# A change to a kernel

A Trainium2 kernel in Tile. Each change is traced through the code before it is run; then its result is given, and at the end why.

## The reference

~~~python
import numpy as np
def setup_inputs():
    batch, heads, seq, dim = 8, 12, 512, 64
    depth = int(np.log2(seq))
    return {
        "Q": np.random.randn(batch, heads, seq, dim).astype(np.float32),
        "K": np.random.randn(batch, heads, seq, dim).astype(np.float32),
        "V": np.random.randn(batch, heads, seq, dim).astype(np.float32),
    }
def reference(Q: np.ndarray, K: np.ndarray, V: np.ndarray) -> np.ndarray:
    batch, heads, seq, dim = Q.shape
    scale = 1.0 / np.sqrt(dim)
    mask = np.zeros((seq, seq))
    for i in range(seq):
        mask[i, i] = 1
        parent = i
        while parent > 0:
            parent = (parent - 1) // 2
            mask[i, parent] = 1
    scores = np.einsum('bhqd,bhkd->bhqk', Q, K) * scale
    scores = scores + (1 - mask) * (-1e9)
    weights = np.exp(scores - np.max(scores, axis=-1, keepdims=True))
    weights = weights / (np.sum(weights, axis=-1, keepdims=True) + 1e-10)
    return np.einsum('bhqk,bhkd->bhqd', weights, V).astype(np.float32)
import numpy as _np_drawn
_drawn = setup_inputs
def setup_inputs():
    _np_drawn.random.seed(105976188)
    return _drawn()
~~~

## The kernel

This version passes the check below.

~~~python
from contextlib import ExitStack
import numpy as np
import ml_dtypes
import concourse.bass as bass
import concourse.tile as tile
from concourse import bass_utils, mybir
from concourse._compat import with_exitstack
CODE = 2048.0
CODE_ROWS = 40
LOADED_ROWS = 48
NOUT = 10
BEHIND = 8
UNITS = (
    ("A", 3), ("B", 3), ("L", 3), ("L", 1), ("A", 0), ("B", 0),
    ("T", 3), ("T", 1), ("T", 0), ("T", 2),
    ("A", 1), ("B", 1), ("L", 0), ("L", 2), ("A", 2), ("B", 2),
)
ROWS = {"T": 0, "L": 32, "A": 64, "B": 96}
TOP = 6
TILE2 = (2, 10, 12, 0)
SELF = (2, 3, 2, 3)
ORDER = (2, 0, 3, 1)
PLACE = (1, 3, 0, 2)
KEY_SLOTS = ((3, 0), (1, 2))
def _nodes(u0):
    return np.concatenate(
        [4 * (ROWS[kind] + np.arange(32)) + t for kind, t in UNITS[u0:u0 + 4]]
    )
def _path(n):
    return [1.0 if c == "1" else -1.0 for c in bin(n + 1)[3:]]
def _mask_codes():
    k1 = np.zeros((64, 128), np.float32)
    q1 = np.zeros((64, 4, 4, 32), np.float32)
    k2 = np.zeros((64, 128), np.float32)
    q2 = np.zeros((64, 4, 4, 32), np.float32)
    def key(codes, row, bits, col, node):
        path = _path(node)
        assert len(path) <= bits
        codes[row:row + len(path), col] = np.array(path) * CODE
        codes[row + bits, col] = -len(path) * CODE
    def query(codes, row, bits, col, node):
        path = _path(node)[:bits]
        codes[(slice(row, row + len(path)),) + col] = path
        codes[(row + bits,) + col] = 1.0
    for c, node in enumerate(_nodes(TOP)):
        key(k1, 0, 7, c, node)
    for t in range(4):
        for c, node in enumerate(_nodes(TILE2[t])):
            key(k2, 10 * t, 9, c, node)
        for p in range(128):
            node = 4 * p + t
            col = (p % 4, PLACE[t], p // 4)
            query(q1, 0, 7, col, node)
            if p >= 32:
                query(q2, 10 * (SELF[t] if p < 64 else t), 9, col, node)
    return np.concatenate([k1, q1.reshape(64, -1), k2, q2.reshape(64, -1)], axis=1)
def _permutations():
    eye = np.eye(128, dtype=np.float32)
    blocks = []
    for block in (0, 1, 0, 2, 3):
        rows = [32 * h + 8 * block + c for c in range(8) for h in range(4)]
        blocks.append(eye[:, rows])
    return np.concatenate([eye] + blocks, axis=1)
@with_exitstack
def kernel_body(
    ctx: ExitStack,
    tc: tile.TileContext,
    Q: bass.AP,
    K: bass.AP,
    V: bass.AP,
    out: bass.AP,
):
    nc = tc.nc
    B, H, S, D = Q.shape
    P = nc.NUM_PARTITIONS
    assert S == 512 and D == 64 and P == 128 and (B * H) % 8 == 0
    scale = float(1.0 / np.sqrt(D))
    NH = B * H
    KB = 8
    GP = KB // 2
    NG = NH // KB
    NP = NG * GP
    fp32 = mybir.dt.float32
    bf16 = mybir.dt.bfloat16
    u32 = mybir.dt.uint32
    AF = mybir.ActivationFunctionType
    ALU = mybir.AluOpType
    Kc = K.rearrange("b h (p s) d -> (b h p) (s d)", s=16)
    Qc = Q.rearrange("b h (p s) d -> (b h p) (s d)", s=16)
    Vr = V.rearrange("b h (p t) d -> p (b h) (t d)", t=4)
    Or = out.rearrange("b h (p t) d -> p (b h) (t d)", t=4)
    perm_dram = nc.inline_tensor(_permutations().astype(ml_dtypes.bfloat16), name="tree_eye")
    code_dram = nc.inline_tensor(
        _mask_codes()[0:LOADED_ROWS].astype(ml_dtypes.bfloat16), name="tree_codes"
    )
    ctx.enter_context(tc.manual_schedule())
    consts = ctx.enter_context(tc.tile_pool(name="consts", bufs=1))
    loads = ctx.enter_context(tc.tile_pool(name="loads", bufs=3))
    beside = ctx.enter_context(tc.tile_pool(name="beside", bufs=2))
    work = ctx.enter_context(tc.tile_pool(name="work", bufs=2))
    etpool = ctx.enter_context(tc.tile_pool(name="etpool", bufs=3))
    small = ctx.enter_context(tc.tile_pool(name="small", bufs=4))
    opool = ctx.enter_context(tc.tile_pool(name="opool", bufs=NOUT))
    psS = ctx.enter_context(tc.tile_pool(name="psS", bufs=1, space=bass.MemoryType.PSUM))
    psT = ctx.enter_context(tc.tile_pool(name="psT", bufs=2, space=bass.MemoryType.PSUM))
    psO = ctx.enter_context(tc.tile_pool(name="psO", bufs=1, space=bass.MemoryType.PSUM))
    ptile = consts.tile([P, 288], bf16)
    codes = consts.tile([P, 1280], bf16)
    first = {name: opool.tile([P, 2, 16, D], fp32, name="of") for name in "KQ"}
    def first_load(eng, name, a):
        src = {"K": Kc, "Q": Qc}[name]
        return eng.dma_start(
            out=first[name][:, a, :, :].rearrange("p s d -> p (s d)"),
            in_=src[P * a:P * a + P, :],
        )
    first_load(nc.sync, "K", 0)
    first_load(nc.scalar, "K", 1)
    nc.sync.dma_start(out=ptile[:, :], in_=perm_dram.ap())
    first_load(nc.scalar, "Q", 1)
    first_load(nc.sync, "Q", 0)
    nc.sync.dma_start(out=codes[0:LOADED_ROWS, :], in_=code_dram.ap())
    eye = ptile[:, 0:128]
    def perm(start):
        return bass.AP(
            ptile.tensor, ptile[:, 128 + 32 * start:129 + 32 * start].offset,
            [list(ptile[:, :].ap[0]), [32 * (3 - start), 2], [1, 64]],
        )
    perms = (perm(1), perm(0))
    k1code = codes[:, 0:128]
    q1code = codes[:, 128:640]
    k2code = codes[:, 640:768]
    q2code = codes[:, 768:1280]
    idle = consts.tile([P, 512], bf16)
    nc.vector.memset(idle[:, :], 0.0)
    warm = small.tile([P, 1], fp32, name="warm")
    nc.vector.memset(warm[:, :], 0.0)
    nc.scalar.activation(out=warm[:, :], in_=warm[:, :], func=AF.Exp, scale=scale)
    NV = 3
    NE = 3
    vts, e2s = [], []
    for n in range(NE):
        e2_n = consts.tile([P, 2, 4, 128], bf16, name=f"e2_{n}")
        nc.vector.memset(e2_n[:, :, :, 0:32], 0.0)
        e2s.append(e2_n)
    for n in range(NV):
        vt_n = consts.tile([P, KB, 5, D + 2], bf16, name=f"vt{n}")
        nc.vector.memset(vt_n[:, :, :, D:D + 1], 1.0)
        vts.append(vt_n)
    ksts, qsts, vsts, kbs, qbs, kts, qts = {}, {}, {}, {}, {}, {}, {}
    pss, obs, ets, ofs = {}, {}, {}, {}
    def load_coarse(kept, name, src, g):
        kept[g] = loads.tile([P, 2, 16, D], bf16, name=name)
        rows = src[32 * KB * g:32 * KB * (g + 1), :]
        return nc.gpsimd.dma_start(
            out=kept[g][:, :, :, :].rearrange("p a s d -> p a (s d)"),
            in_=rows.rearrange("(a r) c -> r a c", a=2),
        )
    def load_k(g):
        return load_coarse(ksts, "kst", Kc, g)
    def load_q(g):
        return load_coarse(qsts, "qst", Qc, g)
    def load_v(g):
        vsts[g] = loads.tile([P, KB, 4, D], bf16, name="vst")
        return nc.gpsimd.dma_start(
            out=vsts[g][:, :, :, :].rearrange("p h t d -> p h (t d)"),
            in_=Vr[:, KB * g:KB * (g + 1), :],
        )
    def put_beside(copy, g, name, halves=(0, 2)):
        kept, out = {"K": (ksts, kbs), "Q": (qsts, qbs)}[name]
        if g not in out:
            out[g] = beside.tile([P, 16, 2, D], bf16, name=name + "b")
        lo, hi = halves
        dst = out[g][:, :, lo:hi, :].rearrange("p s a d -> p a s d")
        if g == 0:
            return copy(out=dst, in_=first[name][:, lo:hi, :, :])
        copy(out=dst, in_=kept[g][:, lo:hi, :, :])
    def spread(copy, g, part):
        vt, vst = vts[g % NV][:, :, :, :].bitcast(u32), vsts[g][:, :, :, :].bitcast(u32)
        w = D // 2
        if part < 4:
            tile0, slot, step = ((1, 3, -3), (1, 1, 1), (2, 0, 3), (2, 2, -1))[part]
            src = vst[32:64, :, slot, :]
            src = bass.AP(
                src.tensor, src.offset, [list(src.ap[0]), list(src.ap[1]), [step * w, 2], [1, w]]
            )
            dst = vt[32 * part:32 * part + 32, :, tile0:tile0 + 3:2, 0:w]
        elif part < 6:
            r = part - 4
            src = vst[64:128, :, 1 - r:4 - r:2, :]
            dst = vt[64 * r:64 * r + 64, :, 2 - r:5 - r:2, 0:w]
        else:
            j = part - 6
            src = vst[0:32, :, UNITS[TOP + j][1], :]
            dst = vt[32 * j:32 * j + 32, :, 0, 0:w]
        return copy(out=dst, in_=src)
    def transpose(g, j):
        if j < 2:
            ps = psT.tile([P, 8, 8, 4, 4], bf16, name="pt")
            for b, t in enumerate(KEY_SLOTS[j]):
                for k in range(4):
                    nc.tensor.transpose(
                        out=ps[:, 4 * b:4 * b + 4, :, k, :].rearrange("p u c h -> p (u c) h"),
                        in_=kbs[g][:, 4 * k + t, :, :].rearrange("p a d -> p (a d)"),
                        identity=perms[b],
                    )
        else:
            ps = psT.tile([P, 2, 4, 4, 32], bf16, name="pt")
            for kk in range(2):
                for t in range(4):
                    nc.tensor.transpose(
                        out=ps[:, kk, :, PLACE[t], :],
                        in_=qbs[g][:, 4 * (2 * (j - 2) + kk) + t, :, :].rearrange("p a d -> p (a d)"),
                        identity=eye,
                    )
        pss[g, j] = ps
    def evac(g, j):
        ps = pss.pop((g, j))
        if j < 2:
            if j == 0:
                kts[g] = work.tile([P, 16, 128], bf16, name="kt")
            src = ps[:, :, :, :, :].rearrange("p (x u) c k h -> p x u (c k h)", x=2)
            base = kts[g][:, :, :]
            def dst(first_unit, x, y):
                return bass.AP(
                    base.tensor, base[:, first_unit:first_unit + 1, :].offset,
                    [list(base.ap[0]), [128 * x, 2], [128 * y, 2], [1, 128]],
                )
            nc.vector.tensor_copy(out=dst((0, 10)[j], 4, 1), in_=src[:, :, 2:4, :])
            nc.vector.tensor_copy(out=dst((2, 3)[j], 6, 4), in_=src[:, :, 0:2, :])
        else:
            if j == 2:
                qts[g] = work.tile([P, 4, 4, 128], bf16, name="qt")
            nc.vector.tensor_copy(
                out=qts[g][:, 2 * (j - 2):2 * (j - 1), :, :].rearrange("p k h n -> p (k h n)"),
                in_=ps[:, :, :, :, :].rearrange("p k h t c -> p (k h t c)"),
            )
    def keys(i, a, u):
        g, x = divmod(i, GP)
        return kts[g][64 * a:64 * a + 64, :, :].rearrange("p u (j h) -> p (u j) h", h=4)[
            :, 32 * u:32 * u + 128, x
        ]
    def queries(i, a, lo, hi):
        g, x = divmod(i, GP)
        return qts[g][64 * a:64 * a + 64, :, x, lo // 4:hi // 4]
    def columns(whole, lo, hi):
        return whole.rearrange("p (k n) -> p k n", k=4)[:, :, lo // 4:hi // 4]
    def scores1(i):
        sp = psS.tile([P, 2, 512], fp32, name="s1")
        for a in range(2):
            rows = slice(64 * a, 64 * a + CODE_ROWS)
            nc.tensor.matmul(
                out=sp[:, a, :], lhsT=k1code[rows, :], rhs=q1code[rows, :], start=True, stop=False
            )
        for a in range(2):
            nc.tensor.matmul(
                out=columns(sp[:, a, :], 0, 512), lhsT=keys(i, a, TOP),
                rhs=queries(i, a, 0, 512), start=False, stop=True,
            )
        et = etpool.tile([P, 2, 4, 128], bf16, name="e1")
        nc.scalar.activation(
            out=et[:, :, :, :].rearrange("p a t (c k) -> p a (t c) k", k=4),
            in_=sp[:, :, :].rearrange("p a (k n) -> p a n k", k=4),
            func=AF.Exp, scale=scale,
        )
        ets[i] = et
    def scores2(i):
        sp = psS.tile([P, 2, 512], fp32, name="s2")
        for a in range(2):
            rows = slice(64 * a, 64 * a + CODE_ROWS)
            nc.tensor.matmul(
                out=columns(sp[:, a, :], 32, 512), lhsT=k2code[rows, :],
                rhs=columns(q2code[rows, :], 32, 512), start=True, stop=False,
            )
        for t, lo, hi in ((2, 32, 192), (0, 192, 256), (3, 288, 448), (1, 448, 512)):
            for a in range(2):
                nc.tensor.matmul(
                    out=columns(sp[:, a, :], lo, hi), lhsT=keys(i, a, TILE2[t]),
                    rhs=queries(i, a, lo, hi), start=False, stop=t == 1,
                )
        e2 = e2s[i % NE]
        src = sp[:, :, :].rearrange("p a (k t c) -> p a t c k", k=4, t=4)
        for a in range(2):
            nc.scalar.activation(
                out=e2[:, a, :, 32:128].rearrange("p t (c k) -> p t c k", k=4),
                in_=src[:, a, :, 8:32, :], func=AF.Exp, scale=scale,
            )
    def values(i):
        g, x = divmod(i, GP)
        if i < NP - 1:
            obs[i] = ob = psO.tile([P, 2, 512], fp32, name="ob")
        else:
            obs[i] = ob = psS.tile([P, 2, 512], fp32, name="s1")
        e1, e2, vt = ets.pop(i), e2s[i % NE], vts[g % NV]
        def product(e, a, t, tile_v, lo=0, hi=128, **flags):
            nc.tensor.matmul(
                out=ob[lo:hi, a, 65 * t:65 * t + 65],
                lhsT=e[:, a, PLACE[t], lo:hi],
                rhs=vt[:, GP * a + x, tile_v, 0:D + 1],
                **flags,
            )
        def halves(a):
            for t in (0, 1):
                product(e2, a, t, 1 + SELF[t], 0, 64, start=False, stop=t == 1)
                product(e2, a, t, 1 + t, 64, 128, start=False, stop=t == 1)
        for a in range(2):
            for t in range(4):
                product(e1, a, t, 0, start=t == 0, stop=False)
            for t in (2, 3):
                product(e2, a, t, 1 + t, start=False, stop=False)
            if i == NP - 1:
                halves(a)
        if i < NP - 1:
            for a in range(2):
                halves(a)
    def norm(i):
        g, x = divmod(i, GP)
        if x == 0:
            ofs[g] = opool.tile([P, 2, GP, 4, D], fp32, name="of")
        o4 = obs.pop(i)[:, :, 0:260].rearrange("p a (t c) -> p a t c", c=D + 1)
        rec = small.tile([P, 2, 4, 1], fp32, name="rec")
        for a, n in ((0, 2),) if i < NP - 1 else ((0, 1), (1, 1)):
            nc.vector.reciprocal(out=rec[:, a:a + n, :, :], in_=o4[:, a:a + n, :, D:D + 1])
            nc.vector.tensor_tensor(
                out=ofs[g][:, a:a + n, x, :, :],
                in0=o4[:, a:a + n, :, 0:D],
                in1=rec[:, a:a + n, :, :].to_broadcast([P, n, 4, D]),
                op=ALU.mult,
            )
    def store(eng, g, a):
        h = KB * g + GP * a
        return eng.dma_start(
            out=Or[:, h:h + GP, :],
            in_=ofs[g][:, a, :, :, :].rearrange("p h t d -> p h (t d)"),
        )
    def store_pair(eng, i, a=0, n=2):
        g, x = divmod(i, GP)
        h = KB * g + GP * a + x
        return eng.dma_start(
            out=Or[:, h:h + GP * (n - 1) + 1:GP, :],
            in_=ofs[g][:, a:a + n, x, :, :].rearrange("p h t d -> p h (t d)"),
        )
    def spread_all(copy, g, parts):
        for part in parts:
            spread(copy, g, part)
    def pool_program():
        yield -1, load_v, 0
        for g in (1, 2):
            yield -1, load_k, g
            yield -1, load_q, g
            yield -1, load_v, g
        yield -1, load_k, 3
        yield -1, load_q, 3
        yield -1, spread_pool, 0
        stored = 0
        for g in range(1, NG):
            yield 4 * g - 8, beside_q, g
            yield 4 * g - 8, spread_pool, g
            if g + 2 < NG:
                yield 4 * g - 3, load_v, g + 2
            if g + 3 < NG:
                yield 4 * g - 3, load_k, g + 3
                yield 4 * g - 3, load_q, g + 3
            while stored < g + 3 - BEHIND:
                for a in range(2):
                    yield 4 * stored + 5, store, (stored, a)
                stored += 1
        for g in range(stored, NG - 1):
            for a in range(2):
                yield 4 * g + 5, store, (g, a)
        for x in range(3):
            yield NP - 3 + x, store_pair, NP - 4 + x
    def beside_q(g):
        put_beside(nc.gpsimd.tensor_copy, g, "Q")
    POOL_PARTS = (6, 7, 8, 9, 4, 5)
    VECTOR_PARTS = (0, 1, 2, 3)
    def spread_pool(g):
        spread_all(nc.gpsimd.tensor_copy, g, POOL_PARTS if g else ())
    program = list(pool_program())
    def pool(i):
        while program and program[0][0] <= i:
            _, f, g = program.pop(0)
            if f is store:
                f(nc.gpsimd, *g)
            elif f is store_pair:
                f(nc.gpsimd, g)
            else:
                f(g)
    def spin(name, n):
        pool, tile_name = (psS, "s1") if name == "s1" else (psO, "ob")
        tile = pool.tile([P, 2, 512], fp32, name=tile_name)
        for _ in range(n):
            nc.tensor.matmul(
                out=tile[:, 0, :], lhsT=idle[:, 0:128], rhs=idle[:, :], start=True, stop=True
            )
    def turn_of(g, j):
        early = {1: (2, 3, 3, 3), 2: (5, 6, 7, 7), 3: (9, 10, 11, 11), 4: (12, 13, 14, 15)}
        return early[g][j] if g in early else 4 * (g - 1) + j
    def beside_turn(g):
        return {1: 1, 2: 4, 3: 8, 4: 11}.get(g, 4 * (g - 1) - 1)
    def spread_turns(g):
        return {0: (0, 0, 0, 0), 1: (4, 4, 4, 4)}.get(g, tuple(4 * g - 3 + n for n in range(4)))
    pool(-1)
    spin("s1", 12)
    for lo, copy in ((0, nc.vector.tensor_copy), (1, nc.scalar.copy)):
        put_beside(copy, 0, "K", (lo, lo + 1))
    for lo, copy in ((1, nc.scalar.copy), (0, nc.vector.tensor_copy)):
        put_beside(copy, 0, "Q", (lo, lo + 1))
    nc.scalar.copy(out=codes[64:64 + CODE_ROWS, :], in_=codes[0:CODE_ROWS, :])
    for j in range(4):
        transpose(0, j)
        evac(0, j)
    for i in range(NP + 1):
        if i < NP:
            scores1(i)
            scores2(i)
        steps = [(g, j) for g in range(1, NG) for j in range(4) if turn_of(g, j) == i]
        for n, (g, j) in enumerate(steps):
            transpose(g, j)
            evac(g, j)
            if n == 0 and i >= 1:
                values(i - 1)
                norm(i - 1)
        if not steps and i >= 1:
            values(i - 1)
            norm(i - 1)
        if i == 0:
            spread_all(nc.scalar.copy, 0, (4, 5))
            spread_all(nc.vector.tensor_copy, 0, (6, 7, 8, 9, 0, 1, 2, 3))
        for g in range(1, NG):
            for part, turn in zip(VECTOR_PARTS, spread_turns(g)):
                if turn == i:
                    spread(nc.vector.tensor_copy, g, part)
            if beside_turn(g) == i:
                put_beside(nc.vector.tensor_copy, g, "K")
        pool(i)
    assert not program
    store_pair(nc.sync, NP - 1, 0, 1)
    store_pair(nc.scalar, NP - 1, 1, 1)
_INS = ['Q', 'K', 'V']
_OUTS = [((8, 12, 512, 64), 'float32')]
def kernel(**inputs):
    import numpy as _np
    import concourse.bacc as _bacc
    import concourse.tile as _tile
    from concourse import mybir as _mybir
    from concourse.bass_utils import run_bass_kernel_spmd as _run
    nc = _bacc.Bacc("TRN2", target_bir_lowering=False, num_devices=1)
    arrays, args = {}, []
    for name in _INS:
        a = _np.ascontiguousarray(inputs[name])
        if a.dtype.kind in "iu":
            a = a.astype(_np.int64)
        arrays[f"in_{name}_dram"] = a
        args.append(nc.dram_tensor(f"in_{name}_dram", a.shape, _mybir.dt.from_np(a.dtype), kind="ExternalInput").ap())
    for i, (shape, dtype) in enumerate(_OUTS):
        dt = _mybir.dt.from_np(_np.dtype(dtype))
        args.append(nc.dram_tensor(f"out_{i}_dram", shape, dt, kind="ExternalOutput").ap())
    with _tile.TileContext(nc) as tc:
        kernel_body(tc, *args)
    r = _run(nc, [arrays], core_ids=[0])
    got = tuple(r.results[0][f"out_{i}_dram"] for i in range(len(_OUTS)))
    return got[0]
~~~

## The check

Each version is built for the chip and then run in the instruction-level simulator with its race detector on. The run must end, and the outputs must be finite and agree with the reference within bounds. A version can fail by a data race, a semaphore race, a deadlock, NaN or inf, wrong values, a read of memory that it has not written, or a refusal by the build. The simulator fills memory that was never written with NaN and refuses most reads of bytes that still belong to an earlier tile. Tile gives a tile its slot at its first write; tiles of one tag take their slots in the order in which the code first writes them, while other ready work may be reordered; a deadlock over slots is found when the kernel is built.

## Change 1, to the kernel above

~~~diff
--- before.py
+++ after.py
@@ -96,7 +96,6 @@
     ctx.enter_context(tc.manual_schedule())
     consts = ctx.enter_context(tc.tile_pool(name="consts", bufs=1))
     loads = ctx.enter_context(tc.tile_pool(name="loads", bufs=3))
-    beside = ctx.enter_context(tc.tile_pool(name="beside", bufs=2))
     work = ctx.enter_context(tc.tile_pool(name="work", bufs=2))
     etpool = ctx.enter_context(tc.tile_pool(name="etpool", bufs=3))
     small = ctx.enter_context(tc.tile_pool(name="small", bufs=4))
@@ -146,7 +145,7 @@
         vt_n = consts.tile([P, KB, 5, D + 2], bf16, name=f"vt{n}")
         nc.vector.memset(vt_n[:, :, :, D:D + 1], 1.0)
         vts.append(vt_n)
-    ksts, qsts, vsts, kbs, qbs, kts, qts = {}, {}, {}, {}, {}, {}, {}
+    ksts, qsts, vsts, kts, qts = {}, {}, {}, {}, {}
     pss, obs, ets, ofs = {}, {}, {}, {}
     def load_coarse(kept, name, src, g):
         kept[g] = loads.tile([P, 2, 16, D], bf16, name=name)
@@ -165,15 +164,9 @@
             out=vsts[g][:, :, :, :].rearrange("p h t d -> p h (t d)"),
             in_=Vr[:, KB * g:KB * (g + 1), :],
         )
-    def put_beside(copy, g, name, halves=(0, 2)):
-        kept, out = {"K": (ksts, kbs), "Q": (qsts, qbs)}[name]
-        if g not in out:
-            out[g] = beside.tile([P, 16, 2, D], bf16, name=name + "b")
-        lo, hi = halves
-        dst = out[g][:, :, lo:hi, :].rearrange("p s a d -> p a s d")
-        if g == 0:
-            return copy(out=dst, in_=first[name][:, lo:hi, :, :])
-        copy(out=dst, in_=kept[g][:, lo:hi, :, :])
+    def cast_first(copy, name, a):
+        kept = {"K": ksts, "Q": qsts}[name]
+        copy(out=kept[0][:, a, :, :], in_=first[name][:, a, :, :])
     def spread(copy, g, part):
         vt, vst = vts[g % NV][:, :, :, :].bitcast(u32), vsts[g][:, :, :, :].bitcast(u32)
         w = D // 2
@@ -198,20 +191,23 @@
             ps = psT.tile([P, 8, 8, 4, 4], bf16, name="pt")
             for b, t in enumerate(KEY_SLOTS[j]):
                 for k in range(4):
-                    nc.tensor.transpose(
-                        out=ps[:, 4 * b:4 * b + 4, :, k, :].rearrange("p u c h -> p (u c) h"),
-                        in_=kbs[g][:, 4 * k + t, :, :].rearrange("p a d -> p (a d)"),
-                        identity=perms[b],
-                    )
+                    for a in range(2):
+                        half = slice(64 * a, 64 * a + 64)
+                        nc.tensor.transpose(
+                            out=ps[half, 4 * b:4 * b + 4, :, k, :].rearrange("p u c h -> p (u c) h"),
+                            in_=ksts[g][:, a, 4 * k + t, :],
+                            identity=perms[b],
+                        )
         else:
             ps = psT.tile([P, 2, 4, 4, 32], bf16, name="pt")
             for kk in range(2):
                 for t in range(4):
-                    nc.tensor.transpose(
-                        out=ps[:, kk, :, PLACE[t], :],
-                        in_=qbs[g][:, 4 * (2 * (j - 2) + kk) + t, :, :].rearrange("p a d -> p (a d)"),
-                        identity=eye,
-                    )
+                    for a in range(2):
+                        nc.tensor.transpose(
+                            out=ps[64 * a:64 * a + 64, kk, :, PLACE[t], :],
+                            in_=qsts[g][:, a, 4 * (2 * (j - 2) + kk) + t, :],
+                            identity=eye,
+                        )
         pss[g, j] = ps
     def evac(g, j):
         ps = pss.pop((g, j))
@@ -348,12 +344,11 @@
             yield -1, load_k, g
             yield -1, load_q, g
             yield -1, load_v, g
-        yield -1, load_k, 3
-        yield -1, load_q, 3
+        yield 0, load_k, 3
+        yield 0, load_q, 3
         yield -1, spread_pool, 0
         stored = 0
         for g in range(1, NG):
-            yield 4 * g - 8, beside_q, g
             yield 4 * g - 8, spread_pool, g
             if g + 2 < NG:
                 yield 4 * g - 3, load_v, g + 2
@@ -369,10 +364,8 @@
                 yield 4 * g + 5, store, (g, a)
         for x in range(3):
             yield NP - 3 + x, store_pair, NP - 4 + x
-    def beside_q(g):
-        put_beside(nc.gpsimd.tensor_copy, g, "Q")
-    POOL_PARTS = (6, 7, 8, 9, 4, 5)
-    VECTOR_PARTS = (0, 1, 2, 3)
+    POOL_PARTS = (6, 7, 8, 9, 4, 5, 3)
+    VECTOR_PARTS = (0, 1, 2)
     def spread_pool(g):
         spread_all(nc.gpsimd.tensor_copy, g, POOL_PARTS if g else ())
     program = list(pool_program())
@@ -393,22 +386,27 @@
                 out=tile[:, 0, :], lhsT=idle[:, 0:128], rhs=idle[:, :], start=True, stop=True
             )
     def turn_of(g, j):
-        early = {1: (2, 3, 3, 3), 2: (5, 6, 7, 7), 3: (9, 10, 11, 11), 4: (12, 13, 14, 15)}
-        return early[g][j] if g in early else 4 * (g - 1) + j
-    def beside_turn(g):
-        return {1: 1, 2: 4, 3: 8, 4: 11}.get(g, 4 * (g - 1) - 1)
+        early = {1: (2, 2, 3, 3), 2: (5, 6, 6, 7), 3: (9, 10, 10, 11), 4: (12, 13, 13, 14)}
+        return early[g][j] if g in early else 4 * (g - 1) + j - 1
     def spread_turns(g):
-        return {0: (0, 0, 0, 0), 1: (4, 4, 4, 4)}.get(g, tuple(4 * g - 3 + n for n in range(4)))
+        return {0: (0, 0, 0), 1: (4, 4, 4)}.get(g, tuple(4 * g - 3 + n for n in range(3)))
+    ksts[0] = loads.tile([P, 2, 16, D], bf16, name="kst")
+    qsts[0] = loads.tile([P, 2, 16, D], bf16, name="qst")
     pool(-1)
     spin("s1", 12)
-    for lo, copy in ((0, nc.vector.tensor_copy), (1, nc.scalar.copy)):
-        put_beside(copy, 0, "K", (lo, lo + 1))
-    for lo, copy in ((1, nc.scalar.copy), (0, nc.vector.tensor_copy)):
-        put_beside(copy, 0, "Q", (lo, lo + 1))
-    nc.scalar.copy(out=codes[64:64 + CODE_ROWS, :], in_=codes[0:CODE_ROWS, :])
-    for j in range(4):
+    cast_first(nc.vector.tensor_copy, "K", 0)
+    cast_first(nc.scalar.copy, "K", 1)
+    for j in range(2):
         transpose(0, j)
         evac(0, j)
+    spin("s1", 7)
+    nc.scalar.copy(out=codes[64:64 + CODE_ROWS, :], in_=codes[0:CODE_ROWS, :])
+    cast_first(nc.scalar.copy, "Q", 1)
+    cast_first(nc.vector.tensor_copy, "Q", 0)
+    for j in range(2, 4):
+        transpose(0, j)
+        evac(0, j)
+    spin("ob", 2)
     for i in range(NP + 1):
         if i < NP:
             scores1(i)
@@ -426,12 +424,11 @@
         if i == 0:
             spread_all(nc.scalar.copy, 0, (4, 5))
             spread_all(nc.vector.tensor_copy, 0, (6, 7, 8, 9, 0, 1, 2, 3))
+            spin("ob", 4)
         for g in range(1, NG):
             for part, turn in zip(VECTOR_PARTS, spread_turns(g)):
                 if turn == i:
                     spread(nc.vector.tensor_copy, g, part)
-            if beside_turn(g) == i:
-                put_beside(nc.vector.tensor_copy, g, "K")
         pool(i)
     assert not program
     store_pair(nc.sync, NP - 1, 0, 1)
~~~

### Trace

1. The diff, in order.
   - The `beside` pool goes, and with it the tags `Kb`/`Qb`, the dicts `kbs`/`qbs` and `put_beside`.
   - `cast_first` casts `first` into `ksts[0]`/`qsts[0]` (tags `kst`/`qst`, 3 slots).
   - `transpose` takes [128,64] inputs from `ksts`/`qsts`, two per former one, into halves of the `pt` bank.
   - `load_k, 3` and `load_q, 3` move to turn 0, and `beside_q` goes.
   - Spread part 3 moves from Vector to Pool.
   - `turn_of` and `spread_turns` change.
   - The prologue is reordered, with added `spin("s1", 7)` and `spin("ob", 2)`; `spin("ob", 4)` is added in the main loop at i = 0.

2. Does anything still name the removed items? `kbs`, `qbs`, `put_beside`, `beside_q` and `beside_turn` lose their definitions together with every use: the two `transpose` branches, `pool_program`, the prologue and the main loop. Space shrinks by the `beside` tiles. This closes.

3. Does `cast_first` give group 0 the layout of a loaded group? `load_coarse` puts row `128a + r` of the 256 at `[r, a]`, through `"(a r) c -> r a c"`. `first_load` puts `src[P*a:P*a+P]` at `first[name][:, a]`. The cast copies `[:, a]` to `[:, a]`, fp32 to bf16, for a = 0 and a = 1 of both K and Q. All four halves are written before `transpose(0, j)` reads them: K before j = 0, 1 and Q before j = 2, 3. Same bytes, closed.

4. Are the half transposes right? Formerly the input was `kbs[:, s, a, d]` flattened to column 64a+d, so the output partition was 64a+d. Now `ksts[g][:, a, s, :]` goes to `ps[64a:64a+64]`, again partition 64a+d. The contraction is still 128 rows, and the moving operand `perms[b]` still has 128 columns. The output is 32 × 4 = 128 elements per partition, and `keys` still reads `kts[64a:64a+64]`. For Q the output is 4 × 32 = 128 as well.

5. Is the half output legal? It starts at PSUM partition 0 or 64 with 64 columns. The Trainium skill's TensorE page says the column tile follows the output's start partition, at 0/32/64/96, so 64 is allowed; `product(..., 64, 128)` already makes such a tile. The PSUM page warns that a 2-byte transpose writes aligned pairs: inner runs here are h = 4 for K and c = 32 for Q, even and 4-byte aligned. It clears bits on its own quadrants and never accumulates, so the second half cannot damage the first half's data. `ps` is 1024 bf16 = 2 KiB, one bank. Both halves are written before `evac` reads all 128 partitions.

6. Slots of `kst`. The `tile()` call for group 0 precedes `pool(-1)`, but slots go by first write. `pool(-1)` emits loads 1 and 2, then stops at `yield 0, load_k, 3`. The order of first writes is therefore 1, 2, 0: three slots, three tiles. Load 3 comes in `pool(0)`, after group 0's transposes. It can take group 0's slot; if it must have group 1's, it waits for PE turn 2, which needs nothing from Pool behind it. `qst` follows the same order, with group 1's reads ending at turn 3.

7. Later loads are emitted before their slot is read out. `pool(1)` emits load_v 3, load_k 4, load_q 4, then `spread_pool(2)`. Load_k 4 needs group 1's tile, read by transposes at turn 2; load_q 4 needs transposes at turn 3. Can this close a cycle? Pool waits for PE turn 3. Up to there PE needs K/Q groups 0 and 1 (loaded), `vt0` (spread by Scalar and Vector from load_v 0), evacuations and norms. None of these sits behind load_q 4. `spread_pool(1)` was emitted in `pool(0)`, ahead. No cycle at this trip.

8. A middle trip, g = 5: `pool(17)` emits load_v 7, load_k 8, load_q 8. Load_q 8 needs transposes (5,2), (5,3) at turns 17 and 18. PE up to turn 18 runs values(17), which uses `vt` of group 4; `spread_pool(4)` was emitted in `pool(9)` and Vector's parts at turns 13 to 15. `spread_pool(6)`, behind load_q 8, serves values(24) at turn 25. The last load is group 11, at g = 8, turn 29; it needs (8,3), at turn 30, while PE there uses group 7's values. No cycle. It does rest on Tile letting PE work go on while a Pool load waits for its slot, which a reordering of other ready work allows.

9. New turns. Group 5 gives 15, 16, 17, 18; group 11 gives 39 to 42, before scores(44). `kts[5]` is first written in turn 15, where its slot belonged to `kts[3]`, last read by scores(15); the loop emits scores before transposes. `qts[5]` comes at turn 17. For early groups, group 1 ends at 3 before scores(4), group 2 at 7 before scores(8), group 4 at 14 before scores(16). All 44 pairs fall within the loop.

10. Part 3 on Pool. Its source is partitions 32:64, slots 2 then 1 by a negative step; its destination is `vt[96:128]`, tiles 2 and 4. Part 5 covers partitions 64:128 in tiles 1 and 3, part 2 covers 64:96 in tiles 2 and 4, and parts 6 to 9 cover tile 0: no overlap. Both memories are SBUF, which GpSimd reaches; the Trainium skill's rule against PSUM is not touched. The offset and counts are those Vector used, and Pool already moves data across partitions in parts 7 to 9. For g = 0 `spread_all` on Vector still lists part 3. Three `VECTOR_PARTS` match three turns in the `zip`.

11. Neighbours of the spins. `spin("s1", 7)` follows another unread `s1` tile on the same PE queue, and scores1(0) starts afresh with `start=True`. The two `ob` spins come before values(0), whose `start=t == 0` clears the whole bank on all quadrants for each a. `idle` is set by memset. The `codes[64:104]` copy moves past K's cast but remains before `scores1(0)`.

12. Weighing: layouts, halves and spread regions agree, and no slot wait closes a cycle. The riskiest new access is load_q(g+3) over group g's tile, emitted before the transposes that release it; it closes because turns up to 4g-2 use only spreads and loads emitted ahead of it. A pass is forecast, with a slot deadlock in the build as the remaining risk.

Verdict before the run: it passes the check (chance of passing: 82 in 100).

### Result

The version passed the check. It also gave the right result on a Trainium2 chip.

## Why change 1 passed

A near version deadlocked:

~~~text
DeadlockException: Deadlock detected!
Tile kst_149 (needed by I-151, InstTensorCopy from kernel.py::171) is waiting for a slot of tag 'kst' (without tag= or offset=, a tile's tag is its name) of pool 'loads' (bufs=3); all of that tag's slots are held by kst_113, kst_119, kst_125.
Tile vst_323 (needed by I-324, InstDMACopy from kernel.py::163) is waiting for a slot of tag 'vst' (without tag= or offset=, a tile's tag is its name) of pool 'loads' (bufs=3); all of that tag's slots are held by vst_111, vst_117, vst_123.
If the tiles on a line above must be live at the same time, raise bufs= for their tag or give some of them another tag.
  line 455, in kernel: with _tile.TileContext(nc) as tc:
~~~

From that version to this one:

~~~diff
--- before.py
+++ after.py
@@ -167,6 +167,4 @@
     def cast_first(copy, name, a):
         kept = {"K": ksts, "Q": qsts}[name]
-        if 0 not in kept:
-            kept[0] = loads.tile([P, 2, 16, D], bf16, name=name.lower() + "st")
         copy(out=kept[0][:, a, :, :], in_=first[name][:, a, :, :])
     def spread(copy, g, part):
@@ -347,6 +345,6 @@
             yield -1, load_q, g
             yield -1, load_v, g
-        yield -1, load_k, 3
-        yield -1, load_q, 3
+        yield 0, load_k, 3
+        yield 0, load_q, 3
         yield -1, spread_pool, 0
         stored = 0
@@ -393,4 +391,6 @@
     def spread_turns(g):
         return {0: (0, 0, 0), 1: (4, 4, 4)}.get(g, tuple(4 * g - 3 + n for n in range(3)))
+    ksts[0] = loads.tile([P, 2, 16, D], bf16, name="kst")
+    qsts[0] = loads.tile([P, 2, 16, D], bf16, name="qst")
     pool(-1)
     spin("s1", 12)
~~~

The place most likely to break is tag `kst`: `bufs=3`, while groups 0 to 3 all want a tile early. Tile gives slots at first write, in code order (the check's text). `yield 0, load_k, 3` keeps `pool(-1)` to groups 1 and 2, so `cast_first` takes the third slot for group 0. Load 3 comes in `pool(0)`, after the group 0 transposes have released that tile.

The near version had `yield -1, load_k, 3`. Its message names `kst_113`, `kst_119` and `kst_125` as holders; counting up by two from `vst_111` in pool order, these are the K tiles of groups 1, 2 and 3. `kst_149`, wanted by an `InstTensorCopy`, is then group 0's. Group 1's tile is freed only by transposes at turn 2, which come after group 0's transposes on the PE, and those need the waiting copy. `vst_323` is load_v 3, likely a consequence: its holders are groups 0 to 2, and group 0's spreads come after that copy on Vector.

Moving the `tile()` calls ahead of `pool(-1)` would not help alone under the first-write rule; that is not run. Before change 1, group 0 lived in `beside` and took no `kst` slot. The chip result was right too.

The trace in hindsight. Step 6 decided it: first writes 1, 2, 0, then load 3 in `pool(0)`.

Step 8, "The last load is group 11, at g = 8, turn 29": true of K and Q, but load_v 11 comes at g = 9, turn 4·9 − 3 = 33.

Step 11, "moves past K's cast": the codes copy already followed K's casts; it now moves ahead of Q's casts.

Step 12, "turns up to 4g-2": for g = 1, 2, 3 the releasing Q transposes end at turns 3, 7, 11, which is 4g − 1. The loads still close there, since those turns use groups already loaded and spread.

Step 8 rested on a guess about Tile letting PE work continue; the build settles that no slot cycle exists.

To carry over. When a tile moves into a tag that prefetch loads already share, list the first writes of that tag in code order and check that the loads emitted ahead leave a slot for the tile whose readers must run first.
